# A change to a kernel

A Trainium2 kernel in raw Bass. Each change is traced through the code before it is run; then its result is given, and at the end why.

## The inputs

From the reference program:

~~~python
D_MODEL = 1024
BATCH = 1
SEQ = 512
DEPTH = 1
RMS_EPS = 1e-6
NEG_INF = -1e30
S5_WIDTH = D_MODEL // 2
S5_GROUP = 16
S5_GROUPS = S5_WIDTH // S5_GROUP
S5_STATE = 64
N_Q_HEADS = 16
N_KV_HEADS = 4
HEAD_DIM = 64
Q_PER_KV = N_Q_HEADS // N_KV_HEADS
WINDOW = 128
ATTN_BLOCK = 128
N_BUCKETS = 32
MAX_DISTANCE = 128
PEER_HEADS = 8
PEER_KEY_DIM = 128
N_SUB_KEYS = 128
N_EXPERTS = N_SUB_KEYS * N_SUB_KEYS
PEER_TOPK = 16
PEER_TOKEN_BLOCK = 128
Q_WIDTH = N_Q_HEADS * HEAD_DIM
KV_WIDTH = N_KV_HEADS * HEAD_DIM
GATE_WIDTH = 2 * D_MODEL
IN_WIDTH = S5_WIDTH + Q_WIDTH + 2 * KV_WIDTH + GATE_WIDTH
DEPTH_2 = 2
A_HEADS = 4
A_QK_DIM = 64
A_V_DIM = 2 * A_QK_DIM
B_Q_HEADS = 8
B_KV_HEADS = 2
B_HEAD_DIM = 64
BAND_BLOCK = 128
C_HEADS = 4
C_Q_RANK = 384
C_KV_RANK = 256
C_NOPE_DIM = 128
C_ROPE_DIM = 64
C_V_DIM = 128
ROPE_THETA = 10000.0
Q_BLOCK = 128
MIX_WIDTH = 512
N_BRANCH = 3
D_FF = 2816
EPS = 1e-6
NEG_INF_2 = -1e30
A_QK_COLS = A_HEADS * 2 * A_QK_DIM
def setup_inputs(seed=0):
    out = dict(first_inputs(seed))
    for name, value in second_inputs(seed + 1).items():
        if name != "x":
            out[name + "_2"] = value
    return out
def setup_inputs(seed=0):
    import zlib
    import numpy as np
    out = dict(_drawn_inputs(seed))
    spreads = {}
    factors = {'ln1_g': 7.16,
     'b_gate': 8.0,
     's5_lambda_re': 8.0,
     's5_log_step': 2.674,
     's5_b_re': 3.605,
     's5_b_im': 3.636,
     's5_c_re': 3.603,
     's5_c_im': 3.57,
     'q_norm_g': 8.0,
     'k_norm_g': 8.0,
     'rel_bias_table': 5.329,
     'attn_sinks': 8.0,
     'ln2_g': 8.0,
     'peer_w_query': 2.982,
     'peer_sub_keys': 2.987,
     'peer_u': 3.305,
     'peer_v': 2.954,
     'b_gate_2': 8.0,
     'b_sinks_2': 25.291,
     'c_q_norm_2': 8.0,
     'c_kv_norm_2': 8.0,
     'a_subln_2': 4.993,
     'ffn2_norm_2': 4.389}
    for name, (base, spread) in spreads.items():
        noise = np.random.default_rng([zlib.crc32(name.encode()), seed]).standard_normal(out[name].shape)
        drawn = base * np.exp(spread * noise) if base else spread * noise
        out[name] = __import__('jax').numpy.asarray(drawn.astype(out[name].dtype))
    for name, factor in factors.items():
        out[name] = (out[name] * factor).astype(out[name].dtype)
    return out
~~~

## The kernel

This version passes the check below. Parts that the changes do not touch are left out, as marked.

~~~python
from contextlib import ExitStack
import numpy as np
import concourse.bass as bass
from concourse import mybir
F32 = mybir.dt.float32
F32R = mybir.dt.float32r
U32 = mybir.dt.uint32
ALU = mybir.AluOpType
ACT = mybir.ActivationFunctionType
AX = mybir.AxisListType
P = 128
T = 512
D = 1024
KD = D // P
# ... lines 15 to 22 left out
STEPS = T // LAG
HEADS1, KV1 = 16, 4
PEER_H, TOPK, SUBK = 8, 16, 128
PICKS = PEER_H * TOPK
FF = 22
AH, BH = 4, 8
C_SCALE = 192.0 ** -0.5
RING = 4
RAWS = 2
WINDOW = 2 * TOPK
# ... lines 33 to 56 left out
        self.tile0, self.chunk0, self.chunks, self.share = tile0, chunk0, chunks, share
# ... lines 58 to 76 left out
AT_1, TILES_1, CHUNKS_1 = places(STAGES_1, 0)
PEER_OUT = CHUNKS_1
CHUNKS_1 += KD
AT_L, TILES_L, CHUNKS_L = places(STAGES_L, 0)
# ... lines 81 to 88 left out
        self.sem, self.before, self.per = sem, before, per
    def at(self, n, l, extra=0):
        if l is None:
            return n + extra
        if l is END:
            return self.before + DEPTH * self.per + n + extra
        return l * self.per + (self.before + n) + extra
# ... lines 96 to 99 left out
def build(nc, d):
    ctx = ExitStack()
    with ctx:
        base = (nc.sbuf_base + 511) // 512 * 512
        top = [base]
        def at(name, shape, dt, offset):
            return nc.alloc_sbuf_tensor_at(name, shape, dt, offset=offset)
# ... lines 107 to 112 left out
        xh = sb("xh", [P, KD, T], F32R)
        xl = sb("xl", [P, KD, T], F32R)
        raw = sb("raw", [P, RAWS, KD * P])
        wh = sb("wh", [P, RING, KD * P], F32R)
        wl = sb("wl", [P, RING, KD * P], F32R)
# ... lines 118 to 228 left out
        qp = a("qp", [P, PEER_H, T])
        kept = a("kept", [P, D])
        sc = a("sc", [P, 2, 4, SUBK])
# ... lines 232 to 243 left out
        token_rms = a("token_rms", [P, NB])
        token_scale = a("token_scale", [P, NB])
        expert = a("expert", [P, NB * PICKS], U32)
        pgate = a("pgate", [P, NB * PICKS])
# ... lines 248 to 265 left out
        psum = ctx.enter_context(nc.psum_tensor("bank", [P, 8 * T], F32))
        bank = [psum[:, i * T:(i + 1) * T] for i in range(8)]
        duo = [psum[:, 2 * i * T:2 * (i + 1) * T] for i in (0, 1)]
        summing = psum[:, 6 * T:8 * T]
        score, turn, total = bank[4:6], bank[6], bank[7]
        def sig(name, before, per):
            return Signal(ctx.enter_context(nc.semaphore(name)), before, per)
        def sem(name):
            return ctx.enter_context(nc.semaphore(name))
        w_loaded = [sem(f"w_loaded{i}") for i in range(RAWS)]
        w_hi = sig("w_hi", 0, 2 * FFN_HI + sum(AT_L[s].tiles for s in HI_STAGES))
        w_split = sig("w_split", TILES_1, TILES_L)
        product = sig("product", TILES_1, done_in_layer(TILES_L))
        acc_read = [sig(f"acc_read{b}", bank_before(b), bank_per_layer(b)) for b in range(4)]
# ... lines 280 to 284 left out
        total_read = sig("total_read", 2 + 8, 3 + 4 + 4 + 4)
# ... lines 286 to 297 left out
        score_read = sig("score_read", 32 + 20, 32 + 32)
# ... lines 299 to 302 left out
        turn_read = sig("turn_read", 1 + 2 + 32, 1 + 1 + 64)
# ... lines 304 to 329 left out
        s5_lags = sem("s5_lags")
        s5_lag_read = sem("s5_lag_read")
        s5_lagged = sem("s5_lagged")
        s5_in = sem("s5_in")
        s5_in_read = sem("s5_in_read")
        s5_state = sem("s5_state")
        s5_c_powers = sem("s5_c_powers")
        s5_out = sem("s5_out")
        s5_gelu = sem("s5_gelu")
# ... lines 339 to 344 stand in the diff
        p_gate = sem("p_gate")
        high_written = sig("high_written", 2, 2 * RING)
        x_half_read = sem("x_half_read")
        fetched = {r: sem(f"fetched_{r}") for r in FIRST_ROWS}
        keys_turned = sig("keys_turned", 0, 1)
        keys_folded = sig("keys_folded", 0, 1)
        p_dot = sem("p_dot")
        p_diag = sem("p_diag")
# ... lines 353 to 359 left out
        def chunk_bank(at_, j):
            c = at_.chunk0 + j
            return c % 4, c // 4
        def whole_at(at_, j, l, extra=0):
            if at_.share > 1:
                return product.sem, product.at(done(at_.tile0, l) + j + 1, l, extra)
            return product.sem, product.at(done(at_.tile0 + at_.first[j] + len(at_.chunks[j]), l), l, extra)
        def read_at(at_, j, l, extra=0):
            b, k = chunk_bank(at_, j)
            return acc_read[b].sem, acc_read[b].at(k + 1, l, extra)
# ... lines 370 to 373 left out
        SUB_KEY_PARTS = [(0, 0, 1), (0, 1, 1), (0, 2, 2), (0, 4, 4)] + [(tc, h0, 4) for tc in range(1, NB) for h0 in (0, 4)]
# ... lines 375 to 378 left out
        BATCH_A, BANKS_A = [[0], [1], [2], [3]], [score[0], score[1], turn, total]
        BATCH_C, BANKS_C = [[0, 1, 2], [3, 4]], [total, turn]
# ... lines 381 to 404 left out
            def next(self, key, k=1):
                self.n[key] = self.n.get(key, 0) + k
                return self.n[key]
# ... lines 408 to 415 left out
        def _(sp):
# ... lines 417 to 420 left out
            def load(n, l, source, nblk, extra=0):
                glob = n if l is None else TILES_1 + n
                slot = glob % RAWS
                if l is not None or n >= RAWS:
                    sp.wait_ge(w_split.sem, w_split.at(n + 1 - RAWS, l, extra))
                sp.dma_start(raw[:, slot, 0:nblk * P], source).then_inc(w_loaded[slot], 16)
# ... lines 427 to 448 left out
            sp.wait_ge(*read_at(AT_1["br_s"], 7, None))
# ... lines 450 to 499 left out
        def _(gp):
# ... lines 501 to 512 left out
            def split(n, l, nblk, extra=0, turns=0, behind_fetch=0):
                glob = n if l is None else TILES_1 + n
                slot, rslot = glob % RING, glob % RAWS
                w = nblk * P
                if l is not None or n >= RING:
                    gp.wait_ge(product.sem, product.at(done(n + 1 - RING, l), l, extra))
# ... lines 519 to 530 left out
                low_half(slot, rslot, w).then_inc(w_split.sem, 1)
# ... lines 532 to 534 left out
            def fetch(n):
# ... lines 536 to 539 left out
                if row_of[n] == "raw":
                    gp.wait_ge(w_split.sem, w_split.at(TILES_1, None))
# ... lines 542 to 545 left out
                elif row_of[n] in ("w1", "w3"):
                    gp.wait_ge(product.sem, product.at(TILES_1 - 2, None))
                elif row_of[n] == "w0":
                    gp.wait_ge(product.sem, product.at(TILES_1, None))
# ... lines 550 to 556 left out
                split(AT_1["query"].tile0 + j, None, KD)
# ... lines 558 to 560 left out
                split(AT_1["query"].tile0 + j, None, KD, behind_fetch=j - 5)
# ... lines 562 to 564 left out
            with gp.Fori(0, DEPTH) as l:
                def rest(tile, hi, nblk, extra=0):
                    slot, rslot = (TILES_1 + tile) % RING, (TILES_1 + tile) % RAWS
                    w = nblk * P
                    gp.wait_ge(w_hi.sem, w_hi.at(hi + 1, l, extra))
                    low_half(slot, rslot, w).then_inc(w_split.sem, 1)
# ... lines 571 to 592 left out
        def _(pe):
            def linear(at_, j, l, operand, ready=None, extra=(0, 0), share=(0, 1)):
                b, k_use = chunk_bank(at_, j)
                if share[0] == 0 and (l is not None or k_use > 0):
                    pe.wait_ge(acc_read[b].sem, acc_read[b].at(k_use, l, extra[1]))
                last = at_.chunks[j][-1][1] - 1
                for n, (k0, k1) in enumerate(at_.chunks[j]):
                    tile = at_.tile0 + at_.first[j] + n
                    slot = (tile if l is None else TILES_1 + tile) % RING
                    if share[0] == 0:
                        pe.wait_ge(w_split.sem, w_split.at(tile + 1, l, extra[0]))
                    step = (k1 - k0) // share[1] if share[1] > 1 else k1 - k0
                    for k in range(k0 + share[0] * step, k0 + (share[0] + 1) * step):
                        if ready and j == 0:
                            signal, first = ready
                            pe.wait_ge(signal.sem, signal.at(first + k + 1, l))
                        c = slice((at_.block(j) + k - k0) * P, (at_.block(j) + k - k0 + 1) * P)
                        ah, al = operand(k)
                        pe.matmul(bank[b][:], wh[:, slot, c], ah, start=k == 0, stop=False)
                        pe.matmul(bank[b][:], wh[:, slot, c], al, start=False, stop=False)
                        mm = pe.matmul(bank[b][:], wl[:, slot, c], ah, start=False, stop=k == last)
                    if share[0] == share[1] - 1:
                        mm.then_inc(product.sem, 1)
            def first_two(at_, l, ready):
                for j in range(2):
                    b, k_use = chunk_bank(at_, j)
                    if l is not None or k_use > 0:
                        pe.wait_ge(acc_read[b].sem, acc_read[b].at(k_use, l))
                pe.wait_ge(w_split.sem, w_split.at(at_.tile0 + 2, l))
                for k in range(KD):
                    pe.wait_ge(ready[0].sem, ready[0].at(ready[1] + k + 1, l))
                    c = slice(k * P, (k + 1) * P)
                    for j in range(2):
                        b, _k = chunk_bank(at_, j)
                        slot = (at_.tile0 + j if l is None else TILES_1 + at_.tile0 + j) % RING
# ... lines 628 to 630 left out
                        if k == KD - 1:
                            mm.then_inc(product.sem, 1)
            def normed(k):
# ... lines 634 to 639 left out
            def wait_total(l):
                n = use.next("total")
                if l is not None or n > 1:
                    pe.wait_ge(total_read.sem, total_read.at(n - 1, l))
            def wait_turn(l):
                n = use.next("turn")
                if l is not None or n > 1:
                    pe.wait_ge(turn_read.sem, turn_read.at(n - 1, l))
# ... lines 648 to 656 left out
            def sum_squares(l):
# ... lines 658 to 660 left out
                pe.matmul(total[:], ones[:], square_sum, start=True, stop=True).then_inc(summed.sem, 1)
# ... lines 662 to 680 left out
            def value_linear(at_, j0, l, operand):
# ... lines 682 to 686 left out
                for n in range(n_tiles):
                    tile = at_.tile0 + first + n
                    slot = (TILES_1 + tile) % RING
                    pe.wait_ge(w_split.sem, w_split.at(tile + 1, l))
                    for m in range(per_tile):
# ... lines 692 to 694 left out
                        for tb in range(NB):
                            b, k_use = chunk_bank(at_, j0 + tb)
                            if k == 0:
                                pe.wait_ge(acc_read[b].sem, acc_read[b].at(k_use, l))
# ... lines 699 to 702 left out
                    mm.then_inc(product.sem, 1)
# ... lines 704 to 708 left out
            def values(n, l, src, at_, j0):
                for f in range(n):
                    pe.wait_ge(*read_at(at_, j0 + f, l))
# ... lines 712 to 714 left out
            ready = normed_ready()
# ... lines 716 to 720 left out
            pe.matmul(turn[0:HEADS1, 0:3 * P], tabs[:, 0:HEADS1], tabs[:, HEADS1:], start=True, stop=True).then_inc(turned.sem, 1)
# ... lines 722 to 748 left out
            def steps_out(half):
# ... lines 750 to 756 left out
                for t in range(8 * half, 8 * half + 8):
                    cols = slice(t % 8 * STEPS, (t % 8 + 1) * STEPS)
# ... lines 759 to 767 left out
            for i, (stage, jj) in enumerate(BESIDE_S5):
                linear(AT_1[stage], jj, None, normed)
                if i in TURN_AFTER:
                    n = 2 * TURN_AFTER.index(i)
                    if n == 0:
                        pe.wait_ge(s5_powers, 1)
                        pe.wait_ge(turn_read.sem, turn_read.at(1, None))
                        pe.wait_ge(total_read.sem, total_read.at(1, None))
# ... lines 776 to 797 left out
            ready = operand_ready(4)
# ... lines 799 to 801 left out
            ready = operand_ready(4)
# ... lines 803 to 815 left out
            def values_pair_1(i):
# ... lines 817 to 819 left out
                pe.wait_ge(turn_read.sem, turn_read.at(3 + i + 2, None))
                for n in range(2):
                    qb = 2 * g + n
                    nk = min(qb + 1, 2)
                    for b in range(nk):
                        k = 2 * n + 2 - nk + b
                        for m in range(2):
                            r = 64 * m
                            mm = pe.matmul(total[r:r + 64, qb * P:(qb + 1) * P], v1[:, qb + 1 - nk + b, (2 * (h // 8) + m) * 64:(2 * (h // 8) + m) * 64 + 64],
# ... lines 829 to 831 left out
            for j in range(0, pairs + 6, 2):
                if j < pairs:
                    if j >= 2:
                        pe.wait_ge(score_read.sem, score_read.at(s0 + j, None))
                    h, g = item_1(j)
                    for n in range(2):
# ... lines 838 to 840 left out
                        for m in range(2):
                            r = 64 * m
                            mm = pe.matmul(score[m][:, (2 * n + 2 - nk) * P:(2 * n + 2) * P], q1[r:r + 64, h // 2, qb * P:(qb + 1) * P],
# ... lines 844 to 850 left out
                if j < pairs:
                    linear(AT_1["gate_a"], j // 4, None, normed, share=(j // 2 % 2, 2))
                if 4 <= j < pairs + 4:
                    turn_1(j - 3)
            t0 = use["total"] - 8
            for j in range(8):
                linear(AT_1["br_a"], j, None, lambda k: (q1h[:, k, :], attended_low(k)), (total_read, t0))
            ready = operand_ready(8)
            for j in range(8):
                linear(AT_1["out"], j, None, pair(mixh1, mixl1), ready)
            ready = normed_ready()
            def token_sums():
                wait_total(None)
                pe.wait_ge(sq_added.sem, KD - 1)
                for tc in range(NB):
                    mm = pe.matmul(total[:, tc:tc + 1], square_sum[:, tc * P:(tc + 1) * P], ones[:, 0:1], start=True, stop=True)
                mm.then_inc(summed.sem, 1)
            def sub_key_scores(n):
                tc, h0, heads = SUB_KEY_PARTS[n]
                for k in range(2):
                    t = pairs + 2 * n + k
                    pe.wait_ge(score_read.sem, score_read.at(t - 1, None))
                    for h in range(h0, h0 + heads):
                        c = (h % 4) * P
                        mm = pe.matmul(score[k][:, c:c + P], qp[64 * k:64 * k + 64, h, tc * P:(tc + 1) * P],
                                       sk[64 * k:64 * k + 64, h, :], start=h == h0, stop=h == h0 + heads - 1, skip_group_check=True)
                    mm.then_inc(scored.sem, 1)
# ... lines 878 to 880 left out
                    mm = pe.transpose(duo[tc % 2][:, k * P:(k + 1) * P], xn[:, k, tc * P:(tc + 1) * P], ident[:])
                mm.then_inc(x_turned, 1)
            def turn_back(tc):
                pe.wait_ge(p_kept, tc + 1)
                for k in range(KD):
                    if tc == NB - 1 and k == KD // 2:
                        mm.then_inc(p_turn, 1)
                        pe.wait_ge(p_kept, NB + 1)
# ... lines 889 to 900 stand in the diff
            linear(query, 2, None, normed, share=(1, 2))
            linear(query, 3, None, normed)
            linear(query, 4, None, normed, share=(0, 2))
            pe.wait_ge(*read_at(query, 2, None))
            pe.wait_ge(*read_at(query, 3, None))
            sub_key_scores(2)
            linear(query, 4, None, normed, share=(1, 2))
            linear(query, 5, None, normed)
            pe.wait_ge(w_split.sem, w_split.at(query.tile0 + 8, None))
            for k in range(KD):
                if k == KD // 2:
                    pe.wait_ge(*read_at(query, 4, None))
                    pe.wait_ge(*read_at(query, 5, None))
                    token_vectors(0)
                c = slice(k * P, (k + 1) * P)
                for j in (6, 7):
                    b, k_use = chunk_bank(query, j)
                    slot = (query.tile0 + j) % RING
                    if k == 0:
                        pe.wait_ge(acc_read[b].sem, acc_read[b].at(k_use, None))
                    pe.matmul(bank[b][:], wh[:, slot, c], xh[:, k, :], start=k == 0, stop=False)
                    pe.matmul(bank[b][:], wh[:, slot, c], xl[:, k, :], start=False, stop=False)
                    mm = pe.matmul(bank[b][:], wl[:, slot, c], xh[:, k, :], start=False, stop=k == KD - 1)
                    if k == KD // 2 - 1 and j == 7:
                        mm.then_inc(x_half_read, 1)
                    if k == KD - 1:
                        mm.then_inc(product.sem, 1)
            pe.wait_ge(*read_at(query, 6, None))
            pe.wait_ge(*read_at(query, 7, None))
            sub_key_scores(3)
            token_vectors(1)
            for q in range(WINDOWS):
# ... lines 933 to 935 left out
                if q % 2 == 1 and q + 3 < WINDOWS:
                    sub_key_scores((q + 3) // 2 + 2)
# ... lines 938 to 950 left out
            with pe.Fori(0, DEPTH) as l:
                use = Counter(**ONE_AHEAD)
                def ffn(up, down):
                    ready = normed_ready()
                    at_ = AT_L[up]
                    first_two(at_, l, ready)
                    sum_squares(l)
                    for j in range(2, 4):
                        linear(at_, j, l, normed)
                    with pe.Fori(0, 10) as i:
                        for j in range(4):
                            linear(at_, j, l, normed, None, (i * 4 + 4, i + 1))
                    at_ = AT_L[down]
                    ready = operand_ready(FF)
                    for j in range(8):
                        linear(at_, j, l, pair(hh, hl), ready)
                ffn("up1", "down1")
                ready = normed_ready()
                first_two(AT_L["in_a"], l, ready)
# ... lines 970 to 975 left out
                for s in range(18):
                    if s < 16:
                        h, qb = divmod(s, NB)
                        for m in range(2):
                            if s > 0:
                                pe.wait_ge(score_read.sem, score_read.at(2 * s + m - 1, l))
# ... lines 982 to 989 left out
                    if s > 1 and s % 4 == 1:
                        h = (s - 2) // 4
                        wait_total(l)
                        pe.wait_ge(turn_read.sem, turn_read.at(t_base + 4 * h + 4, l))
# ... lines 994 to 999 left out
                pe.wait_ge(score_read.sem, score_read.at(32, l))
                pe.wait_ge(turn_read.sem, turn_read.at(use["turn"], l))
                pe.wait_ge(total_read.sem, total_read.at(use["total"], l))
# ... lines 1003 to 1019 left out
                def values_pair_b(i):
# ... lines 1021 to 1024 left out
                    pe.wait_ge(turn_read.sem, turn_read.at(t_base + i + 2, l))
# ... lines 1026 to 1032 left out
                for s in range(0, items_b + 6, 2):
                    if s < items_b:
                        if s > 1:
                            pe.wait_ge(score_read.sem, score_read.at(32 + s, l))
# ... lines 1037 to 1060 left out
                pe.wait_ge(total_read.sem, total_read.at(use["total"], l))
# ... lines 1062 to 1066 left out
                for j in range(8):
                    linear(AT_L["uq"], j, l, pair(chh, chl), (xn_ready, a0))
                    if j == 0:
                        pe.wait_ge(turn_read.sem, turn_read.at(use["turn"], l))
# ... lines 1071 to 1080 left out
                for s in range(18):
# ... lines 1082 to 1093 left out
                    if s >= 8 and s % 8 < 2:
                        h = 2 * (s // 8 - 1) + s % 8
                        wait_total(l)
                        pe.wait_ge(turn_read.sem, turn_read.at(t_base + s - 1, l))
# ... lines 1098 to 1106 left out
                ready = operand_ready(8)
# ... lines 1108 to 1113 left out
        def _(act):
# ... lines 1115 to 1119 left out
            def norm(n, l, source, ready, width, hi, beside):
# ... lines 1121 to 1132 left out
                act.wait_ge(summed.sem, summed.at(use.next("total"), l))
                inverse_root(rstd[:], total[:], width).then_inc(total_read.sem, 1)
                for k in range(n):
                    full, dst = hi(k)
                    act.wait_ge(full_ready.sem, full_ready.at(use.next("xn"), l))
                    act.activation(dst, full, ACT.Copy).then_inc(hi_ready.sem, 1)
            def high_and_square(k, l, gain, ready, warmed=True):
                act.wait_ge(*ready)
                act.activation(xh[:, k, :], x[:, k, :], ACT.Copy, scale=gain).then_inc(hi_ready.sem, 1)
# ... lines 1142 to 1150 left out
            def root(l):
                act.wait_ge(summed.sem, summed.at(use.next("total"), l))
                inverse_root(rstd[:], total[:], D).then_inc(total_read.sem, 1)
            def token_root(l):
                act.wait_ge(turned.sem, turned.at(use.next("turn"), l))
                inverse_root(v_scale, turn[:, 0:NB], D).then_inc(turn_read.sem, 1)
                act.drain()
            def read_values(at_, j0, l, scaled):
                act.wait_ge(*whole_at(at_, j0 + NB - 1, l))
                for tb in range(NB):
                    b, _k = chunk_bank(at_, j0 + tb)
                    act.activation(vt[:, tb, :], bank[b][:], ACT.Copy, scale=v_scale[:, tb:tb + 1] if scaled else 1.0).then_inc(acc_read[b].sem, 1)
            def batch(norms, banks, l, source, ready, width, hi):
# ... lines 1164 to 1172 left out
                for tiles_ in norms:
                    root = batch_work[tiles_[0]]
                    act.activation(root, root, ACT.Exp, scale=-0.5).then_inc(group_root.sem, 1)
                use.next("group", len(norms))
                for k in sum(norms, []):
                    use.next("xn")
                    act.wait_ge(full_ready.sem, full_ready.at(use.next("full"), l))
                    act.activation(hi(k), source(k), ACT.Copy).then_inc(hi_ready.sem, 1)
# ... lines 1181 to 1184 left out
            def copy_turn(dst, l, src=None):
                act.wait_ge(turned.sem, turned.at(use.next("turn"), l))
                act.activation(dst, turn[:] if src is None else src, ACT.Copy).then_inc(turn_read.sem, 1)
            def gate(at_, j, l, dst, bias):
                act.wait_ge(*whole_at(at_, j, l))
                b, _k = chunk_bank(at_, j)
                act.activation(dst, bank[b][:], ACT.Tanh, bias=bias, scale=0.5).then_inc(acc_read[b].sem, 1)
            def scan_step():
                act.wait_ge(c1_loaded, 16)
                act.activation(s5v("step"), c1[:, 32:48], ACT.Exp).then_inc(s5_act, 1)
            def scan_decay():
                act.wait_ge(s5_sin, 1)
                act.activation(s5v("mag"), s5v("lrs"), ACT.Exp).then_inc(s5_act, 1)
# ... lines 1198 to 1210 left out
            for j in range(S5_CH):
                act.wait_ge(*whole_at(AT_1["u"], j, None))
                b, _k = chunk_bank(AT_1["u"], j)
                act.activation(u1[:, j, :].rearrange("p (a n) -> p a n", a=LAG), bank[b][:].rearrange("p (n a) -> p a n", a=LAG),
                               ACT.Copy).then_inc(acc_read[b].sem, 1)
                act.wait_ge(*read_at(AT_1["u"], j, None))
# ... lines 1217 to 1219 left out
            act.activation(c_neg, c_im[:], ACT.Copy, scale=-1.0).then_inc(s5_neg, 1)
            def read_beside(i):
# ... lines 1222 to 1226 left out
                b, _k = chunk_bank(AT_1[stage], jj)
                act.wait_ge(*whole_at(AT_1[stage], jj, None))
                act.activation(dst, bank[b][:], ACT.Copy).then_inc(acc_read[b].sem, 1)
            def copy_powers(n):
                ri, q = divmod(n, 4)
                act.wait_ge(s5_turned, n + 1)
                act.activation(to_state[:, ri, 4 * q:4 * q + 4, :].rearrange("p t s -> p (t s)"), (turn, total)[n % 2][:],
                               ACT.Copy).then_inc(s5_copied, 1)
# ... lines 1235 to 1244 left out
            def gelu_steps(half):
                act.wait_ge(s5_out, half + 1)
                part = y_step[:, 16 * half:16 * half + 16, :].rearrange("p (t h) n -> p h t n", h=2)
                for h in range(2):
                    act.activation(part[:, h, :, :], (turn, total)[h][:].rearrange("p (t n) -> p t n", n=STEPS), ACT.Gelu).then_inc(s5_gelu, 1)
# ... lines 1250 to 1280 left out
            for f in range(2):
                copy_turn(v1[:, :, f * P:(f + 1) * P], None, turn[:].rearrange("p (b e) -> p b e", b=NB))
            def head_squares(j):
                act.wait_ge(*read_at(AT_1["q" if j < 8 else "k"], j if j < 8 else j - 8, None))
# ... lines 1285 to 1287 left out
            def query_root():
                act.wait_ge(qk_sum, 8)
                act.activation(q_rms[:], score[0][:, 0:HEADS1 * NB], ACT.Sqrt, bias=eps[:], scale=1.0 / 64).then_inc(qk_root, 1)
            def key_root(j):
                act.wait_ge(qk_sum, j + 1)
                act.activation(qk_work[2 + j % 2], score[(j + 1) % 2][:], ACT.Sqrt, bias=eps[:], scale=1.0 / 64).then_inc(qk_root, 1)
            for j in range(2):
                head_squares(j)
            for j in range(4):
                act.wait_ge(*whole_at(AT_1["glu"], 2 * j + 1, None))
                b, _k = chunk_bank(AT_1["glu"], 2 * j + 1)
                if j >= 2:
                    act.wait_ge(op_ready.sem, op_ready.at(4 + j - 1, None))
                act.activation(work[:, j % 2, :], bank[b][:], ACT.Tanh, scale=0.5).then_inc(acc_read[b].sem, 1)
# ... lines 1302 to 1309 left out
            act.wait_ge(*whole_at(AT_1["br_s"], 7, None))
            pairs = HEADS1 * NB // 2
            for j in range(pairs + 5):
                if 4 <= j < pairs + 4:
                    i = j - 4
                    lo = (1 - item_1(i)[1]) * P
                    copy_turn(pt1[:, i % 2, lo:T], None, turn[:, lo:T])
                if j < pairs and j % 2 == 0:
                    act.wait_ge(max_ready.sem, max_ready.at(j // 2 + 1, None))
                    for i in (j, j + 1):
                        h, g = item_1(i)
                        c = 2 * (i % 4)
                        for n in range(2):
                            p_ = p_tile_1(i)[:, (2 * n + (g == 0 and n == 0)) * P:(2 * n + 2) * P]
                            act.activation(p_, p_, ACT.Exp, bias=stat[:, c + n:c + n + 1], accum_out=stat[:, 8 + c + n:9 + c + n])
                        act.activation(stat[:, 16 + c:18 + c], stat[:, c:c + 2], ACT.Exp,
                                       bias=c1[:, 48 + h:49 + h]).then_inc(exp_ready.sem, 1)
                if j >= 5 and j % 4 == 1:
                    m = (j - 5) // 4
                    if m == 0:
                        act.wait_ge(*read_at(AT_1["br_s"], 7, None))
                    gate(AT_1["gate_a"], m, None, gate1[:, m, :], cs[:, 8 + m:9 + m])
            skip_total(8)
            for k in range(KD):
# ... lines 1334 to 1349 stand in the diff
                if tc < NB - 1:
                    act.wait_ge(p_mixed, (tc + 1) * PICKS)
                    act.activation(kept[:], summing, ACT.Copy).then_inc(p_kept, 1)
                    return
                act.wait_ge(p_mixed_half, 1)
                act.activation(kept[:, 0:T], summing[:, 0:T], ACT.Copy).then_inc(p_kept, 1)
                act.wait_ge(p_mixed, NB * PICKS)
                act.activation(kept[:, T:2 * T], summing[:, T:2 * T], ACT.Copy).then_inc(p_kept, 1)
            gate_exp(0)
            act.activation(warm, warm, ACT.Gelu)
            for q in range(WINDOWS):
# ... lines 1361 to 1366 left out
                for g, size in enumerate(sizes):
# ... lines 1368 to 1371 left out
                    for n in range(n0, n0 + size):
                        act.activation(weight[:, n:n + 1], active[:, n:n + 1], ACT.Copy, scale=pgate[:, n:n + 1])
                    act.drain()
                    for n in range(n0, n0 + size):
                        if n >= DIAGS:
                            act.wait_ge(p_mixed, n - DIAGS + 1)
                        act.activation(diag[:, n % DIAGS, :], ident[:], ACT.Copy, scale=weight[:, n:n + 1]).then_inc(p_diag, 1)
# ... lines 1379 to 1385 left out
            for k in range(KD):
                c = PEER_OUT + k
                high_and_square(k, None, next_gain[:, k:k + 1], (acc_read[c % 4].sem, c // 4 + 1))
# ... lines 1389 to 1391 left out
            with act.Fori(0, DEPTH) as l:
# ... lines 1393 to 1395 left out
                def gate_l(br, j, bias):
                    act.wait_ge(*read_at(AT_L[f"gate_{br}"], j, l))
                    act.activation(gates[:, j, :], gates[:, j, :], ACT.Tanh, bias=bias, scale=0.5).then_inc(gate_ready.sem, 1)
                def rounded(tile, l, extra=0, landed=0):
                    glob = TILES_1 + tile
                    slot, rslot = glob % RING, glob % RAWS
                    act.wait_ge(product.sem, product.at(done(tile + 1 - RING, l), l, extra))
                    act.wait_ge(w_loaded[rslot], l * (16 * TILES_L // RAWS) + (16 * (glob // RAWS + 1)) + landed)
                    act.activation(wh[:, slot, :], raw[:, rslot, :], ACT.Copy).then_inc(w_hi.sem, 1)
                def rounded_stage(name):
                    for n in range(AT_L[name].tiles):
                        rounded(AT_L[name].tile0 + n, l)
                def ffn(up, down, following):
# ... lines 1409 to 1411 left out
                    with act.Fori(0, 11) as i:
                        for p in range(2):
                            ba, ka = chunk_bank(at_, 2 * p)
                            act.wait_ge(acc_read[ba].sem, acc_read[ba].at(ka + 1, l, i))
                            act.activation(work[:, p, :], work[:, p, :], ACT.Silu).then_inc(silu_ready.sem, 1)
                            for n in range(2):
                                rounded(at_.tile0 + RING + 2 * p + n, l, i * 4, i * (16 * 4 // RAWS))
                    at_ = AT_L[down]
                    for n in range(RING, at_.tiles):
                        rounded(at_.tile0 + n, l)
# ... lines 1422 to 1431 left out
                act.activation(cs[:, 40:42], cs[:, 40:42], ACT.Exp).then_inc(lam_exp.sem, 1)
# ... lines 1433 to 1446 left out
                batch(BATCH_A, BANKS_A, l, lambda k: oraw[:, k, :], lambda k: (total_read.sem, total_read.at(use["total"] - 3 + k, l)),
# ... lines 1448 to 1471 left out
                def squares_c(k):
                    act.wait_ge(*read_at(AT_L["in_c"], k, l))
                    act.activation(batch_work[k], craw[:, k, :], ACT.Square).then_inc(sq_ready.sem, 1)
                def root_c(g, width):
# ... lines 1476 to 1479 left out
                    act.activation(root, root, ACT.Exp, scale=-0.5).then_inc(group_root.sem, 1)
                def high_c(g):
                    for k in BATCH_C[g]:
                        use.next("xn")
                        act.wait_ge(full_ready.sem, full_ready.at(use.next("full"), l))
                        act.activation(chh[:, k, :], craw[:, k, :], ACT.Copy).then_inc(hi_ready.sem, 1)
# ... lines 1486 to 1496 left out
                for s in range(18):
                    if s < 16:
                        act.wait_ge(max_ready.sem, max_ready.at(32 + s + 1, l))
                        act.activation(work[:, s % 4, :], score[s % 2][:], ACT.Exp, bias=stat[:, s % 4:s % 4 + 1],
                                                    scale=C_SCALE, accum_out=stat[:, 8 + s % 4:9 + s % 4]).then_inc(exp_ready.sem, 1)
# ... lines 1502 to 1508 left out
                for j in range(KD):
                    act.wait_ge(mix_summed.sem, mix_summed.at(j + 1, l))
                    b, _k = chunk_bank(AT_L["br_c"], j)
                    act.activation(mixh[:, j, :], bank[b][:], ACT.Copy, scale=0.5).then_inc(mix_high.sem, 1)
# ... lines 1513 to 1527 left out
        def _(dve):
# ... lines 1529 to 1538 left out
            def norm(n, l, src, gain, emit):
                first = use["xn"]
                use.next("xn", n)
                for k in range(n + 1):
                    if k < n:
                        if k == 0:
                            dve.wait_ge(total_read.sem, total_read.at(use.next("total"), l))
# ... lines 1546 to 1569 left out
            def low_and_add(k, l, gain):
                dve.wait_ge(hi_ready.sem, hi_ready.at(use.next("xn"), l))
                dve.scalar_tensor_tensor(xl[:, k, :], x[:, k, :], gain, f32(xh[:, k, :]), ALU.mult, ALU.subtract).then_inc(xn_ready.sem, 1)
# ... lines 1573 to 1579 left out
            def readout(at_, j, l, op, extra=(0, 0), times=1):
                dve.wait_ge(*whole_at(at_, j, l, extra[0]))
                b, _k = chunk_bank(at_, j)
                op(bank[b][:]).then_inc(acc_read[b].sem, 1)
# ... lines 1584 to 1595 left out
            def normalise(t, l, slot, w, sink):
# ... lines 1597 to 1605 left out
                dve.tensor_scalar(work[:, slot, 0:w], work[:, slot, 0:w], r_, None, ALU.mult).then_inc(prob_ready.sem, 1)
# ... lines 1607 to 1693 left out
            dve.wait_ge(turned.sem, turned.at(use.next("turn"), None))
            dve.tensor_tensor(brow, turn[0:HEADS1, 0:3 * P], nmask[:], ALU.add).then_inc(turn_read.sem, 1)
# ... lines 1696 to 1747 left out
            for half in range(2):
# ... lines 1749 to 1754 left out
                dve.tensor_tensor(work[:, 1, :], c_, score[1][:], ALU.mult).then_inc(s5_in_read, 1)
# ... lines 1756 to 1804 left out
            for j in range(4):
                dve.wait_ge(*read_at(AT_1["glu"], 2 * j + 1, None))
                t_ = work[:, 2 + j % 2, :]
                if j == 0:
                    dve.wait_ge(turn_read.sem, turn_read.at(3, None))
# ... lines 1810 to 1815 left out
            dve.reciprocal(q_scale[:], q_rms[:])
# ... lines 1817 to 1819 left out
            for j in range(8):
                dve.wait_ge(*read_at(AT_1["gate_s"], j, None))
                readout(AT_1["br_s"], j, None,
# ... lines 1823 to 1827 left out
            use.next("turn", 2)
# ... lines 1829 to 1831 left out
            for t in range(pairs // 2 + 3):
                if t < pairs // 2:
                    c = 4 * (t % 2)
                    for i in (2 * t, 2 * t + 1):
                        h, g = item_1(i)
                        tile, bank_ = p_tile_1(i), score[i % 2]
# ... lines 1838 to 1843 left out
                        ins.then_inc(score_read.sem, 1)
# ... lines 1845 to 1857 left out
                if t >= 4 and t % 2 == 0:
                    dve.wait_ge(summed.sem, summed.at(use.next("total"), None))
                    split(total[:], q1h[:, (t - 4) // 2, :], attended_low((t - 4) // 2)).then_inc(total_read.sem, 1)
                if 1 <= t < pairs // 2 + 1:
# ... lines 1862 to 1866 left out
                    dve.reciprocal(r_, r_)
# ... lines 1868 to 1874 left out
            for j in range(8):
                dve.wait_ge(*read_at(AT_1["gate_a"], j, None))
                readout(AT_1["br_a"], j, None,
                        lambda ps, j=j: dve.scalar_tensor_tensor(work[:, 2 + j % 2, :], gate1[:, j, :], 1.0, ps, ALU.add, ALU.mult))
                settle()
                dve.tensor_tensor(mix1[:, j, :], mix1[:, j, :], work[:, 2 + j % 2, :], ALU.add)
                settle()
                split(mix1[:, j, :], mixh1[:, j, :], mixl1[:, j, :], 0.5).then_inc(op_ready.sem, 1)
            dve.wait_ge(x_back, 16)
            use.next("sq", KD)
# ... lines 1885 to 1893 stand in the diff
                for b, (src, key) in enumerate(jobs):
                    dve.max(value(key, 0), src)
                settle()
                for b, (src, key) in enumerate(jobs):
                    dve.max_index(index(key, 0), value(key, 0), src)
                    dve.match_replace(left[b], value(key, 0), src, LOW)
                settle()
                for b, (src, key) in enumerate(jobs):
                    dve.max(value(key, 8), left[b])
                settle()
                for b, (src, key) in enumerate(jobs):
                    dve.max_index(index(key, 8), value(key, 8), left[b])
                settle()
            both = (0, 1)
            def read_scores(n):
                tc, h0, n_heads = SUB_KEY_PARTS[n]
# ... lines 1910 to 1917 stand in the diff
                    read_scores(heads[0])
                elif q % 2 == 0:
                    read_scores(q // 2 + 2)
                top16([(sc[:, k, 2 * (q % 2) + h, :], (h, k)) for h in heads for k in range(2)], SUBK,
                      lambda key, o: vals[:, key[0], key[1], o:o + 8], lambda key, o: idx[:, key[0], key[1], o:o + 8])
            def pick_pairs(q, heads=both):
                hs = slice(heads[0], heads[-1] + 1)
                grid = [P, len(heads), TOPK, TOPK]
                dve.tensor_copy(idxf[:, hs].rearrange("p h k j -> p (h k j)"), idx[:, hs].rearrange("p h k j -> p (h k j)"))
# ... lines 1927 to 1931 left out
            def pick_experts(q, heads=both):
                hs = slice(heads[0], heads[-1] + 1)
# ... lines 1934 to 1948 left out
                cols = slice(q * WINDOW + heads[0] * TOPK, q * WINDOW + (heads[-1] + 1) * TOPK)
                e0, e1 = (eid[:, k, hs, :].rearrange("p h k -> p (h k)") for k in range(2))
                dve.scalar_tensor_tensor(expert[:, cols], e0, float(SUBK), e1, ALU.mult, ALU.add).then_inc(p_pick, 1)
                dve.tensor_tensor(pgate[:, cols].rearrange("p (h k) -> p h k", h=len(heads)), best[:, hs],
                                  best[:, hs, 0:1].to_broadcast([P, len(heads), TOPK]), ALU.subtract).then_inc(p_best, 1)
                settle()
            def gates_of(q):
                dve.wait_ge(p_exp, q + 1)
                g_ = pgate[:, q * WINDOW:(q + 1) * WINDOW].rearrange("p (h k) -> p h k", h=2)
                dve.tensor_reduce(gsum[:], g_, AX.X, ALU.add)
                settle()
                dve.reciprocal(gsum[:], gsum[:])
                settle()
                dve.tensor_tensor(g_, g_, gsum[:].unsqueeze(2).to_broadcast([P, 2, TOPK]), ALU.mult).then_inc(p_gate, 1)
                settle()
            def add_block(tc):
                dve.wait_ge(p_turn, tc + 1)
                for h in range(2):
                    part = x[:, 4 * h:4 * h + 4, tc * P:(tc + 1) * P]
                    ins = dve.tensor_tensor(part, part, duo[tc % 2][:, h * T:(h + 1) * T].rearrange("p (k t) -> p k t", k=4), ALU.add)
                ins.then_inc(p_added, 1)
# ... lines 1970 to 1975 stand in the diff
            gates_of(0)
            dve.tensor_copy(next_gain[:], lc_all[:, 0:KD])
            for q in range(WINDOWS):
                tc = q // 4
                if q % 4 == 0:
                    dve.wait_ge(x_turned, tc + 1)
                for g in range(WINDOW // QUAD):
                    for n in range(q * WINDOW + g * QUAD, q * WINDOW + (g + 1) * QUAD):
                        row = row_tiles[row_of[n]][:, 0:D]
                        dve.wait_ge(fetched[row_of[n]], 16 * row_use[n])
                        dve.scalar_tensor_tensor(row, row, token_scale[:, tc:tc + 1], duo[tc % 2], ALU.mult, ALU.mult,
# ... lines 1987 to 2010 left out
            for half in range(2):
                dve.wait_ge(p_turn, NB + half)
                for k in range(4 * half, 4 * half + 4):
                    c = PEER_OUT + k
                    part = x[:, k, (NB - 1) * P:NB * P]
                    dve.tensor_tensor(part, part, duo[(NB - 1) % 2][:, k * P:(k + 1) * P], ALU.add).then_inc(acc_read[c % 4].sem, 1)
# ... lines 2017 to 2021 left out
            with dve.Fori(0, DEPTH) as l:
                use = Counter()
                def rstd_ready():
                    dve.wait_ge(total_read.sem, total_read.at(use.next("total"), l))
                def scaled(dst, scale=None):
                    if scale is None:
                        return lambda ps: dve.tensor_tensor(dst, ps, rstd[:], ALU.mult)
                    return lambda ps: dve.scalar_tensor_tensor(dst, ps, scale, rstd[:], ALU.mult, ALU.mult)
                def lcol(name, n=0):
                    return lc[:, LC[name] + n:LC[name] + n + 1]
                def ffn(up, down, gain):
# ... lines 2033 to 2037 left out
                    with dve.Fori(0, 11) as i:
                        for p in range(2):
# ... lines 2040 to 2046 left out
                            cols = bass.ds(i * (2 * T) + p * T, T)
                            split(h_, hhf[:, cols], hlf[:, cols]).then_inc(op_ready.sem, 1)
# ... lines 2049 to 2053 left out
                def branch(br, first):
                    for j in range(8):
# ... lines 2056 to 2060 left out
                        elif br == "b":
                            dve.wait_ge(*whole_at(AT_L["br_b"], j, l))
                            b, _k = chunk_bank(AT_L["br_b"], j)
                            dve.scalar_tensor_tensor(bank[b][:], g_, 1.0, bank[b][:], ALU.add, ALU.mult)
                            settle()
                            dve.tensor_tensor(mix[:, j, :], mix[:, j, :], bank[b][:], ALU.add).then_inc(acc_read[b].sem, 1)
                        else:
                            dve.wait_ge(*whole_at(AT_L["br_c"], j, l))
                            b, _k = chunk_bank(AT_L["br_c"], j)
                            ins = dve.scalar_tensor_tensor(bank[b][:], g_, 1.0, bank[b][:], ALU.add, ALU.mult)
                            if j > 1:
                                ins.then_inc(acc_read[(b - 2) % 4].sem, 1)
                            settle()
                            dve.tensor_tensor(bank[b][:], mix[:, j, :], bank[b][:], ALU.add).then_inc(mix_summed.sem, 1)
                            if j > 0:
                                mix_rest(j - 1)
                    if br == "c":
                        mix_rest(KD - 1)
                        settle()
                        for j in (KD - 2, KD - 1):
                            b, _k = chunk_bank(AT_L["br_c"], j)
                            dve.memset(stat[:, 55 + j:56 + j], 0.0).then_inc(acc_read[b].sem, 1)
                    settle()
                def mix_rest(j):
                    b, _k = chunk_bank(AT_L["br_c"], j)
                    dve.wait_ge(mix_high.sem, mix_high.at(j + 1, l))
                    dve.scalar_tensor_tensor(mix_low(j), bank[b][:], 0.5, f32(mixh[:, j, :]), ALU.mult, ALU.subtract).then_inc(op_ready.sem, 1)
                def head_out(c):
                    dve.wait_ge(summed.sem, summed.at(use.next("total"), l))
                    split(total[:], oh[:, c, :], ol[:, c, :]).then_inc(total_read.sem, 1)
# ... lines 2091 to 2129 left out
                for s in range(18):
                    if s < 16:
# ... lines 2132 to 2134 left out
                        for m in range(2):
                            dve.wait_ge(scored.sem, scored.at(2 * s + m + 1, l))
                            dve.scalar_tensor_tensor(work[:, w0 + m, :], bias, -(2.0 ** (-2 * (h + 1))), score[m][:],
                                                     ALU.mult, ALU.add).then_inc(score_read.sem, 1)
# ... lines 2139 to 2154 left out
                    if s > 1 and s % 4 == 1:
                        dve.wait_ge(summed.sem, summed.at(use.next("total"), l))
                        dve.tensor_copy(oraw[:, (s - 2) // 4, :], total[:]).then_inc(total_read.sem, 1)
# ... lines 2158 to 2174 left out
                for t in range(items_b // 2 + 3):
                    if t < items_b // 2:
                        for i in (2 * t, 2 * t + 1):
# ... lines 2178 to 2182 left out
                            dve.scalar_tensor_tensor(p_tile_b(i)[:, 0:w], rel_b[:, c0:c0 + w], -(2.0 ** -(head_b(h) + 1)), score[i % 2][:, 0:w],
                                                     ALU.mult, ALU.add).then_inc(score_read.sem, 1)
# ... lines 2185 to 2267 left out
def tiles(w, cols=None):
# ... lines 2269 to 2378 left out
~~~

## The check

Each version is built for the chip and then run in the instruction-level simulator with its race detector on. The run must end, and the outputs must be finite and agree with the reference within bounds. A version can fail by a data race, a semaphore race, a deadlock, NaN or inf, wrong values, a read of memory that it has not written, or a refusal by the build. The simulator fills memory that was never written with NaN and refuses most reads of bytes that still belong to an earlier tile. The race detector takes semaphore waits and drains, with what follows from them, as order. Queue order serves between TensorE's matmuls and transposes, except in the row-tile case below; on another engine it does not order a compute instruction's write after an earlier compute instruction's read, whatever the distance. It also counts as data races, when nothing orders them, two engines on one PSUM bank and 32-partition quadrant, reads included; two matmuls from different row tiles of one tiling mode into one bank and quadrant; and two Pool instructions in which different Q7 cores both read or both write the same 16 partitions, the cores being counted from each operand's start partition. A wait on an engine's compute instruction covers its earlier compute instructions. Most reads of SBUF or PSUM bytes last written under another tensor's name are refused, padding included.

## Change 1, to the kernel above

~~~diff
--- before.py
+++ after.py
@@ -339,6 +339,8 @@
         s5_y_out = sem("s5_y_out")
         s5_y_in = [sem(f"s5_y_in{j}") for j in range(S5_CH)]
         brow_ready = sem("brow_ready")
+        query_first = sem("query_first")
+        query_first_read = sem("query_first_read")
         p_pick = sem("p_pick")
         p_best = sem("p_best")
         p_exp = sem("p_exp")
@@ -889,12 +891,27 @@
                     mm = pe.transpose(duo[tc % 2][:, k * P:(k + 1) * P], kept[:, k * P:(k + 1) * P], ident[:])
                 mm.then_inc(p_turn, 1)
             query = AT_1["query"]
-            linear(query, 0, None, normed, ready)
-            token_sums()
-            linear(query, 1, None, normed, share=(0, 2))
-            pe.wait_ge(*read_at(query, 0, None))
-            sub_key_scores(0)
-            linear(query, 1, None, normed, share=(1, 2))
+            def first_query(k, tokens):
+                b, _k = chunk_bank(query, 0)
+                slot, c = query.tile0 % RING, slice(k * P, (k + 1) * P)
+                pe.matmul(bank[b][:, tokens], wh[:, slot, c], xh[:, k, tokens], start=k == 0, stop=False)
+                pe.matmul(bank[b][:, tokens], wh[:, slot, c], xl[:, k, tokens], start=False, stop=False)
+                return pe.matmul(bank[b][:, tokens], wl[:, slot, c], xh[:, k, tokens], start=False, stop=k == KD - 1)
+            b, k_use = chunk_bank(query, 0)
+            pe.wait_ge(acc_read[b].sem, acc_read[b].at(k_use, None))
+            pe.wait_ge(w_split.sem, w_split.at(query.tile0 + 1, None))
+            for k in range(KD):
+                pe.wait_ge(ready[0].sem, ready[0].at(ready[1] + k + 1, None))
+                mm = first_query(k, slice(0, P))
+            mm.then_inc(query_first, 1)
+            for k in range(KD):
+                if k == 3:
+                    pe.wait_ge(query_first_read, 1)
+                    sub_key_scores(0)
+                    token_sums()
+                mm = first_query(k, slice(P, T))
+            mm.then_inc(product.sem, 1)
+            linear(query, 1, None, normed)
             linear(query, 2, None, normed, share=(0, 2))
             pe.wait_ge(*read_at(query, 1, None))
             sub_key_scores(1)
@@ -1334,16 +1351,19 @@
                 gain2 = c1[:, C1["ln2"] + k:C1["ln2"] + k + 1]
                 high_and_square(k, None, gain2, read_at(AT_1["out"], k, None), False)
                 act.activation(xn[:, k, :], x[:, k, :], ACT.Copy, scale=gain2).then_inc(scaled_x, 1)
+            act.wait_ge(query_first, 1)
+            act.activation(qp[:, 0, 0:P], bank[chunk_bank(AT_1["query"], 0)[0]][:, 0:P], ACT.Copy).then_inc(query_first_read, 1)
             act.wait_ge(summed.sem, summed.at(use.next("total"), None))
             act.activation(token_rms[:], total[:, 0:NB], ACT.Sqrt, bias=eps[:], scale=1.0 / D).then_inc(total_read.sem, 1)
             for j in range(8):
                 b, _k = chunk_bank(AT_1["query"], j)
                 act.wait_ge(*whole_at(AT_1["query"], j, None))
-                act.activation(qp[:, j, :], bank[b][:], ACT.Copy).then_inc(acc_read[b].sem, 1)
+                tokens = slice(P if j == 0 else 0, T)
+                act.activation(qp[:, j, tokens], bank[b][:, tokens], ACT.Copy).then_inc(acc_read[b].sem, 1)
             def gate_exp(q):
                 act.wait_ge(p_best, q + 2)
                 cols = slice(q * WINDOW, (q + 1) * WINDOW)
-                act.activation(pgate[:, cols], pgate[:, cols], ACT.Exp).then_inc(p_exp, 1)
+                act.activation(pgate[:, cols], pgate[:, cols], ACT.Exp, scale=token_scale[:, q // 4:q // 4 + 1]).then_inc(p_exp, 1)
             def keep(tc):
                 if tc > 0:
                     act.wait_ge(p_turn, tc)
@@ -1885,9 +1905,6 @@
             for j in range(8):
                 readout(AT_1["out"], j, None, lambda ps, j=j: dve.tensor_tensor(x[:, j, :], x[:, j, :], ps, ALU.add))
                 low_and_add(j, None, c1[:, C1["ln2"] + j:C1["ln2"] + j + 1])
-            dve.wait_ge(total_read.sem, total_read.at(use.next("total"), None))
-            dve.reciprocal(token_scale[:], token_rms[:])
-            settle()
             LOW = -3.0e38
             def top16(jobs, n, value, index):
                 left = [sc2[:, b * n:(b + 1) * n] for b in range(len(jobs))]
@@ -1910,8 +1927,8 @@
                 h0 %= 4
                 for k in range(2):
                     dve.wait_ge(scored.sem, scored.at(s0 + pairs + 2 * n + k + 1, None))
-                    dve.tensor_scalar(sc[:, k, h0:h0 + n_heads, :].rearrange("p h n -> p (h n)"), score[k][:, h0 * P:(h0 + n_heads) * P],
-                                      token_scale[:, tc:tc + 1], None, ALU.mult).then_inc(score_read.sem, 1)
+                    dve.tensor_copy(sc[:, k, h0:h0 + n_heads, :].rearrange("p h n -> p (h n)"),
+                                    score[k][:, h0 * P:(h0 + n_heads) * P]).then_inc(score_read.sem, 1)
                 settle()
             def pick_keys(q, heads=both):
                 if q == 0:
@@ -1970,6 +1987,9 @@
             for h in both:
                 pick_keys(0, (h,))
                 pick_pairs(0, (h,))
+                if h == 0:
+                    dve.wait_ge(total_read.sem, total_read.at(use.next("total"), None))
+                    dve.reciprocal(token_scale[:], token_rms[:])
                 pick_experts(0, (h,))
             read_scores(2)
             pick_keys(1)
~~~

### Trace

1. The diff, in order.
 - Semaphores `query_first` and `query_first_read` are added.
 - PE: query chunk 0 is split by tokens. Columns 0:128 run over k=0..7, then `query_first` rises. Columns 128:512 follow over k=0..7. At k==3 the code waits for `query_first_read`, then issues `sub_key_scores(0)` and `token_sums()`. Chunk 1 becomes one whole `linear`.
 - ACT: one copy `bank -> qp[:, 0, 0:P]` is added before the total read. The j=0 copy now covers only columns 128:512. `gate_exp` gains `scale=token_scale[...]`.
 - DVE: the total wait and the reciprocal leave the place after the "out" readouts. `read_scores` becomes a plain `tensor_copy`. The wait and the reciprocal return inside the loop at h == 0, without a settle.

2. Semaphore counts. `query_first` is raised once, on the last `mm` of the first pass, and ACT waits for 1. `query_first_read` is raised once, by the ACT copy, and PE waits for 1. Each has one incrementer and one waiter, so neither wait can be met by another increment.

3. PE entry to chunk 0. The old `linear` waited for `acc_read[b].at(k_use)`, for `w_split.at(tile0 + 1)`, and for `ready` at `first + k + 1`. The new code writes all three: `acc_read[b].at(k_use, None)`, `w_split.at(query.tile0 + 1, None)` and `ready[0].at(ready[1] + k + 1, None)`. The slot `query.tile0 % RING` is what `linear` computes when l is None. `product` still rises once for chunk 0, on the last matmul, so later `product` values stay as before.

4. Accumulation bits. The first pass at k=0 has `start=True`; k=1..7 add, with `stop` at k=7. The second pass at k=0 has `start=True` on columns 128:512, which clears the bits of the whole 2 KiB bank. Does that damage columns 0:128? Only bits are cleared, no data, and no matmul adds to columns 0:128 afterwards. The values there stay intact.

5. Who touches the bank after `query_first`? PE issues these lines:
 `mm.then_inc(query_first, 1)`
 `for k in range(KD): if k == 3: pe.wait_ge(query_first_read, 1) ... mm = first_query(k, slice(P, T))`.
 - k=0: no wait; three matmuls write `bank[b][:, 128:512]`.
 - k=1: three more, no wait.
 - k=2: three more, no wait.
 - k=3: the wait for `query_first_read` stands here for the first time.
 - k=7: follows in queue order after that wait.
 ACT runs `act.wait_ge(query_first, 1)` and then `act.activation(qp[:, 0, 0:P], bank[...][:, 0:P], ACT.Copy)`. `b` is `chunk_bank(query, 0)[0]` on both sides, so both engines use the same 2 KiB bank, and both cover partitions 0..127, all four quadrants.

6. Is there any order between the nine matmuls of k=0..2 and the ACT read? `query_first` places the read after the first pass only. `query_first_read` places k=3 and later after the read. For k=0..2, PE waits on nothing that ACT raises after its read, and ACT waits on nothing raised by those nine matmuls: `product` rises only at k=7, and ACT waits for it only after this copy. So the pair is unordered. Do the disjoint columns 0:128 and 128:512 save it? The Trainium skill's PSUM page says a collision goes by bank and 32-partition quadrant, disjoint columns included, and the check counts it the same way. The access is a data race, and on silicon the read would likely collide, since ACT wakes just as the second pass starts.

7. Could a deadlock come before it? ACT needs `query_first`, which needs the eight `ready` counts. The DVE low halves supply these in a loop that no longer stands behind the total. ACT's `high_and_square` calls come before its new wait. `query_first_read` then follows, and PE passes k==3. `sub_key_scores(0)` waits for `score_read` at t - 1, raised by earlier DVE reads. `token_sums` waits for the previous total read and for `sq_added`. ACT reads the total next. No cycle shows.

8. `sub_key_scores(0)` uses `SUB_KEY_PARTS[0] = (0, 0, 1)`: block 0, head 0, hence `qp[.., 0, 0:128]`. That is exactly what the new copy wrote, and `query_first_read` orders it. The j=0 copy later fills columns 128:512 from `whole_at`, so nothing of `qp` is left unwritten. Later scores wait on `read_at(query, 1)`, whose ACT copy comes after j=0.

9. The removed scale. The scores are now unscaled per token. The factor 1/rms is positive and the same for every key of one token, so the ranking is kept, apart from roundings. `pgate` is the best score less the top one, and `Exp` with `scale=token_scale[:, q // 4]` restores the factor, q // 4 being the token block. A [P, 1] scale operand is legal for ScalarE.

10. The moved reciprocal. DVE waits for `total_read` after `pick_pairs(0, (0,))`. PE issues the scores that feed this pick ahead of the sums, so no loop forms. `token_scale` is written before `pick_experts(0, (0,))`, whose `p_best` rises later on DVE; `gate_exp(0)` waits for `p_best` at 2, and that wait covers the earlier reciprocal. The DVE readers of `token_scale` in the window loop come after `pick_experts`, which contains `settle()`.

11. Forecast: the values and the moved scale hold together, and no hang is visible. The ACT read of query bank columns 0:128 against PE's k=0..2 writes to the same bank is unordered on every schedule, and the race detector should report it first.

Verdict before the run: it fails with a data race (chance of passing: 4 in 100).

### Result

The version failed with a data race.

~~~text
PsumBankConflict: PSUM bank conflict (core 0): Activation READ(bank) and the earlier PE WRITE(bank) both use PSUM bank 0, partitions 0-31, and nothing orders them: the earlier instruction is PE instruction #1940 and engine Activation is only synchronized with PE instructions through #1931.
Prior Instruction I-7962 :  PE Matmult out=[dt.float32@bank_set+128:[[4096, 128], [1, 384]]] in=[dt.float32r@xh_50_set+1152:[[4096, 128], [1, 384]], dt.float32r@wl_54_set+2304:[[4096, 128], [1, 128]]] start_tensor_calc=False stop_tensor_calc=False tile_size=(128, 128) tile_position=(0, 0) 
Current Instruction I-15476 : ACT Activation wait:S[query_first]>=1 out=[dt.float32@qp_139_set:[[4096, 128], [1, 128]]] in=[dt.float32@bank_set:[[4096, 128], [1, 128]], 0, 1, 0] func=ActivationFunctionType.Copy  update:S[query_first_read]++1
~~~

## Trying a fix

Steps 5 and 6 found this race: ACT waits for `query_first`, raised by PE #1931, while #1940, the last of the nine second-pass matmuls, writes the same bank 0 from column 128 at k=2. A repair can put `query_first_read` before the first of the nine; the scores may stay at k==3.

~~~diff
--- before.py
+++ after.py
@@ -905,7 +905,7 @@
                 mm = first_query(k, slice(0, P))
             mm.then_inc(query_first, 1)
+            pe.wait_ge(query_first_read, 1)
             for k in range(KD):
                 if k == 3:
-                    pe.wait_ge(query_first_read, 1)
                     sub_key_scores(0)
                     token_sums()
~~~

All 24 second-pass matmuls now follow ACT's read of bank 0, and its later read of columns 128:512 follows `product`. No new cycle forms, since the ACT copy needs only `query_first`, raised before the wait, and no count changes. The same wait still orders `qp` for `sub_key_scores(0)`. The remaining risks are a fault behind the first one in the moved reciprocal, or expert picks that differ because unscaled scores round differently; both look small. Chance of passing: 87 in 100.

The patched version passed the check.

The run confirms that the wait closes the race, and it shows no second fault; the patched version was not run on a chip. The patch cures the fault. It gives up the overlap of the ScalarE copy with the first nine second-pass matmuls, while the scores and token sums stay at k == 3. A separate PSUM bank for the first pass, suitably guarded, would be another place to mend it.

## Why change 1 failed

The rule that decides is bank × 32-partition quadrant, whatever the columns; the check states it, and so does the Trainium skill's PSUM page. Before the change, ScalarE read the query bank only after `product` rose on the chunk's last matmul, and the bank's next use waited for `acc_read`.

On a chip. That page reports `PSUM_COLLISION` and mostly wrong read data for a TensorE write overlapping a ScalarE read, disjoint columns included. This kernel was not run on one.

The trace in hindsight. The forecast was right. Step 6 decided it, with the trips counted in step 5.

Step 7 is false where it says the low halves come in "a loop that no longer stands behind the total": the removed wait stood after that loop, so the loop stood ahead of it before the change too. Its conclusion does not depend on this.

The patched version keeps the plain score copy, the scaled `Exp` and the moved reciprocal, so its pass bears out steps 9 and 10 in the simulator, and the absence of a deadlock there.

To carry over. When one PSUM result is split so that another engine reads its first columns early, check every access by any engine other than the reader, here TensorE's writes, between the signal for that read and the wait for its completion; an access to other columns of the same bank and quadrant still conflicts.
